# A change to a kernel

A Trainium2 kernel in raw Bass. Each change is traced through the code before it is run; then its result is given, and at the end why.

## The inputs

From the reference program:

~~~python
D_MODEL = 1024
BATCH = 1
SEQ = 1024
DEPTH = 2
N_MIXERS = 2
N_ATTN_LAYERS = (DEPTH + 1) // 2
N_MLSTM_LAYERS = DEPTH // 2
ATTN_HEADS = 16
ATTN_HEAD_DIM = D_MODEL // ATTN_HEADS
DILATION_PATTERNS = ((128, 1), (512, 4), (2048, 16))
N_GROUPS = len(DILATION_PATTERNS)
ATTN_GROUP_WIDTH = ATTN_HEADS * ATTN_HEAD_DIM
ATTN_IN_WIDTH = 3 * N_GROUPS * ATTN_GROUP_WIDTH
REL_BUCKETS = 32
REL_MAX_DISTANCE = 2048
MLSTM_HEADS = 4
MLSTM_V_DIM = D_MODEL // MLSTM_HEADS
MLSTM_QK_DIM = MLSTM_V_DIM // 2
MLSTM_CHUNK = 64
CONV_WIDTH = 4
MLSTM_QK_WIDTH = 2 * MLSTM_HEADS * MLSTM_QK_DIM
MLSTM_VW = MLSTM_HEADS * MLSTM_V_DIM
MLSTM_IN_WIDTH = MLSTM_QK_WIDTH + MLSTM_VW + D_MODEL + 2 * MLSTM_HEADS
D_FF = 4 * D_MODEL
EPS = 1e-6
kernel_name = "hybrid_dilated_attn_mlstm_trunk"
_drawn_inputs = setup_inputs
def setup_inputs(seed: int = 0) -> dict:
    key = jax.random.key(seed)
    ks = jax.random.split(key, 20)
    f32 = jnp.float32
    res_scale = (2.0 * DEPTH) ** -0.5
    nrm = lambda k, shape, sc: jax.random.normal(k, shape, f32) * sc
    f_bias = jnp.linspace(3.0, 6.0, MLSTM_HEADS, dtype=f32)
    gate_bias = jnp.concatenate([
        nrm(ks[9], (N_MLSTM_LAYERS, MLSTM_HEADS), 0.1),
        f_bias[None] + nrm(ks[10], (N_MLSTM_LAYERS, MLSTM_HEADS), 0.1)], axis=-1)
    return {
        "x": nrm(ks[0], (BATCH, SEQ, D_MODEL), 1.0),
        "mixer_norm": 1.0 + nrm(ks[1], (DEPTH, D_MODEL), 0.02),
        "mlp_norm": 1.0 + nrm(ks[2], (DEPTH, D_MODEL), 0.02),
        "rel_bias": nrm(ks[3], (REL_BUCKETS, N_GROUPS, ATTN_HEADS), 0.5),
        "attn_w_in": nrm(ks[4], (N_ATTN_LAYERS, D_MODEL, ATTN_IN_WIDTH), D_MODEL ** -0.5),
        "attn_q_gain": 1.0 + nrm(ks[5], (N_ATTN_LAYERS, N_GROUPS, ATTN_HEAD_DIM), 0.02),
        "attn_k_gain": 1.0 + nrm(ks[6], (N_ATTN_LAYERS, N_GROUPS, ATTN_HEAD_DIM), 0.02),
        "attn_w_out": nrm(ks[7], (N_ATTN_LAYERS, ATTN_GROUP_WIDTH, D_MODEL), ATTN_GROUP_WIDTH ** -0.5 * res_scale),
        "mlstm_w_in": nrm(ks[8], (N_MLSTM_LAYERS, D_MODEL, MLSTM_IN_WIDTH), D_MODEL ** -0.5),
        "mlstm_gate_bias": gate_bias,
        "mlstm_conv_w": nrm(ks[11], (N_MLSTM_LAYERS, CONV_WIDTH, MLSTM_QK_WIDTH), CONV_WIDTH ** -0.5),
        "mlstm_conv_b": nrm(ks[12], (N_MLSTM_LAYERS, MLSTM_QK_WIDTH), 0.02),
        "mlstm_out_gain": 1.0 + nrm(ks[13], (N_MLSTM_LAYERS, MLSTM_HEADS, MLSTM_V_DIM), 0.02),
        "mlstm_w_out": nrm(ks[14], (N_MLSTM_LAYERS, MLSTM_VW, D_MODEL), MLSTM_VW ** -0.5 * res_scale),
        "mlp_w_in": nrm(ks[15], (DEPTH, D_MODEL, D_FF), D_MODEL ** -0.5),
        "mlp_w_out": nrm(ks[16], (DEPTH, D_FF, D_MODEL), D_FF ** -0.5 * res_scale),
    }
def setup_inputs(seed=0):
    import zlib
    import numpy as np
    out = dict(_drawn_inputs(seed))
    spreads = {}
    factors = {'mixer_norm': 7.587,
     'mlp_norm': 3.364,
     'attn_q_gain': 8.0,
     'attn_k_gain': 8.0,
     'mlstm_conv_b': 200.0,
     'mlstm_out_gain': 186.36}
    for name, (base, spread) in spreads.items():
        noise = np.random.default_rng([zlib.crc32(name.encode()), seed]).standard_normal(out[name].shape)
        drawn = base * np.exp(spread * noise) if base else spread * noise
        out[name] = __import__('jax').numpy.asarray(drawn.astype(out[name].dtype))
    for name, factor in factors.items():
        out[name] = (out[name] * factor).astype(out[name].dtype)
    return out
~~~

## The kernel

This version passes the check below. Parts that the changes do not touch are left out, as marked.

~~~python
import math
from contextlib import ExitStack, contextmanager
import numpy as np
import concourse.bass as bass
from concourse import mybir
F32 = mybir.dt.float32
F32R = mybir.dt.float32r
ALU = mybir.AluOpType
ACT = mybir.ActivationFunctionType
AX = mybir.AxisListType
P = 128
DM = 1024
SEQ = 1024
KT = DM // P
TT = SEQ // P
HALF = 512
# ... lines 17 to 20 left out
HD = DM // HEADS
PAIRS = HEADS // 2
SECTIONS = PAIRS * NG
# ... lines 24 to 27 left out
MH = 4
DK = 128
DV = 256
CHUNKS = SEQ // P
# ... lines 32 to 48 left out
def split_matmul(pe, out, a_hi, a_lo, b_hi, b_lo, first, last):
    pe.matmul(out, a_hi, b_hi, start=first, stop=False)
    pe.matmul(out, a_hi, b_lo, start=False, stop=False)
    return pe.matmul(out, a_lo, b_hi, start=False, stop=last)
# ... lines 53 to 77 left out
def phase_semaphores(nc, prefix, earlier=()):
    made = list(earlier)
    def sem(name):
        made.append(nc.alloc_semaphore(name=prefix + name))
        return made[-1]
    yield sem
    nc.clear_and_free_semaphores(made)
    nc.all_engine_barrier()
# ... lines 86 to 92 left out
EARLY = KT // 2
# ... lines 94 to 96 left out
        sb = lambda n, s: ctx.enter_context(nc.sbuf_tensor(n, s, F32))
# ... lines 98 to 103 left out
        sb = lambda n, s, d=F32: ctx.enter_context(nc.sbuf_tensor(n, s, d, side="right"))
        self.w1 = sb("w1_hi", [P, KT, W3], F32R), sb("w1_lo", [P, KT, W3], F32R)
        self.raw = sb("raw", [P, 4, W3])
# ... lines 107 to 109 left out
        sb = lambda n, s, d: ctx.enter_context(nc.sbuf_tensor(n, s, d))
        self.w0 = sb("w0_hi", [P, KT, W3], F32R), sb("w0_lo", [P, KT, W3], F32R)
class FirstProjection:
    def __init__(self, nc, ctx, x_dram, xT, w_out, mlp_gain, mixer_gain):
        sb = lambda n, s, d=F32: ctx.enter_context(nc.sbuf_tensor(f"first_{n}", s, d))
        self.x_dram, self.xT, self.mlp_gain, self.mixer_gain = x_dram, xT, mlp_gain, mixer_gain
        self.sems = []
        self.stream = WeightStream(nc, ctx, self.sem_of(nc), "first", [w_out[n] for n in range(KT)])
        self.w7_hi, self.w7_lo = sb("w7_hi", [P, EARLY, P], F32R), sb("w7_lo", [P, EARLY, P], F32R)
        self.gain = sb("gain", [P, 2, KT])
        sb("gain_pad", [P, 112])
        self.w7_hi_done, self.w7_lo_done = self.sem_of(nc)("w7_hi_done"), self.sem_of(nc)("w7_lo_done")
    def sem_of(self, nc):
        def sem(name):
            self.sems.append(nc.alloc_semaphore(name="first_" + name))
            return self.sems[-1]
        return sem
    def load(self, sp, n):
        if 2 <= n < EARLY + 2:
            sp.wait_ge(self.w7_lo_done, n - 1)
        self.stream.load(sp, n)
    def high(self, act, n):
        raw = self.stream.raw[:, n % 2, (KT - 1) * P:KT * P]
        act.wait_ge(self.stream.raw_in[n % 2], 16 * (n // 2 + 1))
        act.copy(self.w7_hi[:, n, :], raw).then_inc(self.w7_hi_done, 1)
        act.copy(self.stream.hi[:, n % 2, :], self.stream.raw[:, n % 2, :]).then_inc(self.stream.hi_done, 1)
    def low(self, pool, n):
        raw = self.stream.raw[:, n % 2, (KT - 1) * P:KT * P]
        pool.wait_ge(self.w7_hi_done, n + 1)
        pool.tensor_tensor(self.w7_lo[:, n, :], raw, self.w7_hi[:, n, :].bitcast(F32), ALU.subtract).then_inc(self.w7_lo_done, 1)
        self.stream.low(pool, n)
def attention_phase(nc, ones, ident, buffers, first, banks, total, norm_gain, hT_hi, hT_lo, x_dram, x_rows, rel_bias, onehot, wqkv,
                    q_gain, k_gain, bias_dram, yT_dram):
    with ExitStack() as ctx:
        sb = lambda n, s, d=F32: ctx.enter_context(nc.sbuf_tensor(n, s, d))
        sem = ctx.enter_context(phase_semaphores(nc, "at_"))
        raw, sq, v_out = buffers.raw, buffers.sq, buffers.v_out
        w_hi, w_lo = (buffers.w0[0], buffers.w1[0]), (buffers.w0[1], buffers.w1[1])
# ... lines 148 to 184 left out
        part = sb("part", [64, NG, 2, 16])
        den = sb("den", [64, 2, 16])
        share = sb("share", [64, NG, 2, 16])
        ps_qk, ps_t, ps_s, ps_p, ps_o = banks[0:2], banks[3], banks[4:6], banks[6], banks[7]
        ps_bias = [ps_p, ps_o, ps_s[0]]
        stat_dram = nc.dram_tensor("stat_dram", [NG, 2, 2, SEQ], F32, kind="Internal").ap()
        v_dram = nc.dram_tensor("v_dram", [2, SEQ, P], F32, kind="Internal").ap()
# ... lines 192 to 198 left out
        squared, reduced, rs_done, qkn_done = sem("squared"), sem("reduced"), sem("rs_done"), sem("qkn_done")
# ... lines 200 to 217 left out
        y_in, y_hi_done, y_lo_done = [sem(f"y_in{k}") for k in range(KT - 1)], sem("y_hi_done"), sem("y_lo_done")
        piece_used, x_kept, gain_in = sem("piece_used"), sem("x_kept"), sem("gain_in")
        y_hi, y_lo = hT_hi, hT_lo
        block = ctx.enter_context(nc.Block())
# ... lines 222 to 383 left out
        def _(pe):
            def step(st, j):
                N = st
                T = TT * N + j
                U = T - TT
# ... lines 389 to 529 left out
        def _(act):
# ... lines 531 to 547 left out
            def step(st, j):
                N = st
                T = TT * N + j
                U = T - TT
# ... lines 552 to 655 left out
        def _(dve):
# ... lines 657 to 680 left out
            def step(st, j):
                N = st
                T = TT * N + j
                U = T - TT
# ... lines 685 to 845 left out
        def _(pool):
# ... lines 847 to 859 left out
            def step(st, j):
                N = st
                T = TT * N + j
                U = T - TT
# ... lines 864 to 882 left out
                if st == SECTIONS + 1 and j == 3:
                    first.low(pool, 2)
                if st == LAST_SUPER and j == 0:
                    first.low(pool, 3)
# ... lines 887 to 897 stand in the diff
        if n >= self.RAW:
            sp.wait_ge(self.lo_done, n - self.RAW + 1)
        sp.dma_start(self.raw[:, n % self.RAW, :], self.pieces[n]).then_inc(self.raw_in[n % self.RAW], 16)
    def high(self, act, n):
        if n >= len(self.pieces):
            return
        act.wait_ge(self.raw_in[n % self.RAW], 16 * (n // self.RAW + 1))
        if n >= self.begun + 2:
            done, value = self.done_at(n - 2)
            act.wait_ge(done, value)
        act.copy(self.hi[:, n % 2, :], self.raw[:, n % self.RAW, :]).then_inc(self.hi_done, 1)
    def low(self, pool, n):
        pool.wait_ge(self.hi_done, n + 1)
        pool.tensor_tensor(self.lo[:, n % 2, :], self.raw[:, n % self.RAW, :], self.hi[:, n % 2, :].bitcast(F32),
                           ALU.subtract).then_inc(self.lo_done, 1)
    def ready(self, pe, n):
        pe.wait_ge(self.lo_done, n + 1)
    def block(self, n, k):
        cols = slice(k * P, (k + 1) * P)
        return self.hi[:, n % 2, cols], self.lo[:, n % 2, cols]
    def row(self, n, kk):
        cols = slice(kk * HALF, (kk + 1) * HALF)
        return self.hi[:, n % 2, cols], self.lo[:, n % 2, cols]
CONV = 4
LINE_PAD = 24
PAD_COLS = SEQ + 56
QK_PIECES = 2 * MH
VO_CHUNKS = 4
VO_PIECES = 4 * VO_CHUNKS
# ... lines 927 to 932 stand in the diff
class CellPlan:
    def __init__(self, nc, ctx):
        sb = lambda n, s, d=F32: ctx.enter_context(nc.sbuf_tensor(f"plan_{n}", s, d))
        per_head = lambda n, d=F32: sb(n, [P, CHUNKS, MH], d)
        self.a, self.inter, self.floor = per_head("a"), per_head("inter"), per_head("floor")
        self.decay, self.key_w = per_head("decay"), per_head("key_w")
        self.row_hi, self.row_lo = per_head("row_hi", F32R), per_head("row_lo", F32R)
# ... lines 940 to 946 stand in the diff
        self.qk, self.v1, self.gates, self.plan, self.og_dram = qk, v1, gates, plan, og_dram
        self.gate_w, self.gate_bias, self.conv_w, self.conv_b = gate_w, gate_bias, conv_w, conv_b
        self.sig = sb("sig", [P, 2, HALF])
        self.a_turned, self.run_turned, self.top_turned = (sb(n, [CH, P]) for n in ("a_turned", "run_turned", "top_turned"))
        self.size, self.low, self.log_f = per_head("size"), per_head("low"), per_head("log_f")
# ... lines 952 to 955 left out
        self.upto, self.below = sb("upto", [P, P]), sb("below", [P, P])
# ... lines 957 to 961 left out
        self.cw = sb("cw", [P, QK_PIECES, CONV])
# ... lines 963 to 977 stand in the diff
            self.junk = sb("junk", [P, DV])
            self.r_den, self.sums = sb("r_den", [P, 2, MH]), sb("sums", [P, 2, MH])
            self.rms, self.factor, self.minus_half = sb("rms", [P, MH]), sb("factor", [P, MH]), sb("minus_half", [P, MH])
            sb("small_pad", [P, CELL_SMALL_PAD])
            self.W = sb("W", [P, 2, MH, P])
# ... lines 983 to 991 stand in the diff
        self.kw = rstd[:].rearrange("p (c h s) -> p c h s", c=2, h=MH)
# ... lines 993 to 999 stand in the diff
        self.kw_done, self.within, self.from_state, self.grown = sem("mc_kw_done"), sem("mc_within"), sem("mc_from_state"), sem("mc_grown")
# ... lines 1001 to 1009 stand in the diff
            sp.dma_start(self.og[:, c % 2, :], self.og_dram[c]).then_inc(self.og_in[c % 2], 16)
    def gpsimd(self, pool, products_done, products):
# ... lines 1012 to 1027 left out
        for c in range(CHUNKS + 1):
            if c + 3 < CHUNKS:
                if c >= 2:
                    pool.wait_ge(self.y_done, MH * (c - 1))
# ... lines 1032 to 1037 stand in the diff
                    pool.wait_ge(self.factored, c - 1)
                pool.tensor_tensor(self.rms[:], self.sums[:, (c - 1) % 2], self.minus_half[:], ALU.pow).then_inc(self.root, 1)
    def scalar(self, act):
# ... lines 1041 to 1047 left out
        def carry(c, h):
# ... lines 1049 to 1052 left out
            act.activation(self.carried[:, n % 2, :], self.ps_st[n % 2][:, 0:VW], ACT.Copy,
                           scale=self.plan.inter[:, c, h:h + 1]).then_inc(self.carried_done, 1)
        def square_sum(c, h):
# ... lines 1056 to 1060 left out
                act.wait_ge(self.summed, MH * c + h)
            act.activation(self.junk[:], self.num[:, c % 3, h, 0:DV], ACT.Square, scale=self.r_den[:, c % 2, h:h + 1],
# ... lines 1063 to 1070 stand in the diff
        key_weights(0, range(MH))
        key_weights(1, range(MH))
        for c in range(CHUNKS):
# ... lines 1074 to 1086 left out
            if c + 2 < CHUNKS:
                key_weights(c + 2, range(2, MH))
            if c >= 1:
# ... lines 1090 to 1095 stand in the diff
            keep_y(c, 0)
            keep_y(c, 1)
    def vector(self, dve):
# ... lines 1099 to 1111 left out
        def head(c, h):
            n = MH * c + h
            dve.wait_ge(self.carried_done, n + 1)
            dve.wait_ge(self.within, n + 1)
            if c >= 3:
                dve.wait_ge(self.y_done, n - 3 * MH + 1)
            dve.tensor_tensor(self.num[:, c % 3, h, :], self.ps_in[n % 2][:, 0:VW], self.carried[:, n % 2, :], ALU.add)\
                .then_inc(self.num_done, 1)
            dve.wait_ge(self.grown, n + 1)
            if c >= 1:
                dve.wait_ge(self.state_done, n - MH + 1)
            dve.scalar_tensor_tensor(self.state[:, h, :], self.state[:, h, :], self.plan.decay[:, c, h:h + 1], self.ps_d[:, 0:VW],
                                     ALU.mult, ALU.add).then_inc(self.state_done, 1)
# ... lines 1125 to 1138 left out
        def factors(c):
# ... lines 1140 to 1142 left out
            dve.tensor_tensor(self.factor[:], self.r_den[:, c % 2], self.rms[:], ALU.mult).then_inc(self.factored, 1)
        def outputs(c, heads):
            dve.wait_ge(self.factored, c + 1)
            dve.wait_ge(self.og_in[c % 2], 16 * (c // 2 + 1))
            for h in heads:
                if c >= 1:
# ... lines 1149 to 1154 stand in the diff
            weigh_keys(c)
        for c in range(CHUNKS):
            head(c, 0)
            if c >= 2:
                factors(c - 2)
                outputs(c - 2, (0, 1))
            head(c, 1)
# ... lines 1162 to 1167 stand in the diff
                weigh_scores(c + 2)
            if c >= 1:
# ... lines 1170 to 1180 stand in the diff
            if c >= 2:
                pe.wait_ge(self.W_done, c)
# ... lines 1183 to 1185 left out
            pe.matmul(self.ps_row[c][:], self.plan.ones[:], flat(self.spread_lo[:, c % 2]), start=False, stop=True).then_inc(self.rows_mm, 1)
        def scores(c):
            cols = slice(c * P, (c + 1) * P)
# ... lines 1189 to 1192 left out
            for h in range(MH):
                mm = pe.matmul(self.ps_s[:, h * P:(h + 1) * P], self.qk[:, MH + h, cols], self.qk[:, h, cols], start=True, stop=True)
            mm.then_inc(self.scored, 1)
        def keys(c):
# ... lines 1197 to 1204 stand in the diff
        def head(c, h):
            n = MH * c + h
            if n >= 2:
                pe.wait_ge(self.carried_done, n - 1)
            if c >= 1:
                pe.wait_ge(self.state_done, n - MH + 1)
            pe.matmul(self.ps_st[n % 2][:, 0:VW], self.qk[:, h, c * P:(c + 1) * P], self.state[:, h, :], start=True, stop=True)\
                .then_inc(self.from_state, 1)
            pe.wait_ge(self.W_done, c + 1)
            if n >= 2:
                pe.wait_ge(self.num_done, n - 1)
            else:
                pe.wait_ge(self.E_done, MH * (n + 1))
            pe.matmul(self.ps_in[n % 2][:, 0:VW], self.W[:, c % 2, h, :], self.v1[:, c, h, :], start=True, stop=True).then_inc(self.within, 1)
            pe.wait_ge(self.kw_done, c + 1)
            if n >= 1:
                pe.wait_ge(self.state_done, n)
# ... lines 1222 to 1234 stand in the diff
        bank_read(1)
# ... lines 1236 to 1238 left out
        bank_read(3)
# ... lines 1240 to 1279 stand in the diff
            for q in range(2 * KT):
# ... lines 1281 to 1302 left out
        for key in order:
            user_before[key] = users.get(bank_of[key])
# ... lines 1305 to 1311 stand in the diff
            return read_place[key] + 1
        def piece_done(n):
# ... lines 1314 to 1321 left out
            if v % 4 == 3:
                return tile_mm, TT * (v // 4 + 1)
            return product, len(order) + 3 * (v // 4) + v % 4 + 1
        pieces = [w_out[n] for n in range(KT)]
# ... lines 1326 to 1350 stand in the diff
        if mixes:
            cell.begin(sem, banks, total, rstd)
        block = ctx.enter_context(nc.Block())
# ... lines 1354 to 1361 left out
        def wait_h(pe, stage, k, half):
            m = 2 * k + half
            pe.wait_ge(h_lo_done, 2 * KT * stage + (m if stage else outs.index(m)) + 1)
        @block.sync
        def _(sp):
            def store_gates(c):
# ... lines 1368 to 1381 stand in the diff
                    sp.dma_start(mix.cb[:], mix.conv_b).then_inc(small_in, 16)
                    sp.dma_start(mix.g_raw[:], mix.gate_w).then_inc(small_in, 16)
# ... lines 1384 to 1389 stand in the diff
                store_gates(VO_CHUNKS - 1)
                for i in range(OG_SLOTS):
                    sp.wait_ge(og_out[i], 16 * len(range(i, TT * VO_CHUNKS // 2, OG_SLOTS)))
                cell.sync(sp)
            if out_dram is not None:
                for m in range(2 * KT):
                    d, half = final_output(1, m)
                    sp.wait_ge(freed, read(final_key(1, m)))
                    sp.dma_start(out_dram[d][:, half_cols(half)], xT[:, d, half_cols(half)]).then_inc(stored, 16)
# ... lines 1399 to 1405 stand in the diff
                stream.low(pool, MIX0 + 1)
                pool.wait_ge(freed, read(("mlp", FCH - 1, 2 * KT - 1, 1)))
                pool.memset(mix.padded[:, :, 0:CONV - 1], 0.0).then_inc(zeroed, 1)
                pool.memset(mix.v1[:, :, :, DV:VW], 1.0).then_inc(zeroed, 1)
                pool.memset(mix.upto[:], 1.0).then_inc(const_set, 1)
                pool.memset(mix.below[:], 0.0).then_inc(const_set, 1)
# ... lines 1412 to 1425 left out
        def _(act):
            def final_tile(stage, m):
                d, half = final_output(stage, m)
                cols = half_cols(half)
                count = 2 * KT * stage + m
                act.wait_ge(freed, read(final_key(stage, m)))
                act.activation(hT_hi[:, d, cols], xT[:, d, cols], ACT.Copy, scale=gain[:, stage, d:d + 1]).then_inc(h_hi_done, 1)
                if count >= 2:
                    act.wait_ge(x_summed, count - 1)
                act.activation(squares[:, m % 2], xT[:, d, cols], ACT.Square).then_inc(x_squared, 1)
# ... lines 1436 to 1442 left out
            if begun:
                stream.high(act, EARLY)
                stream.high(act, EARLY + 1)
                for m, i in enumerate(outs):
                    if i > PROJECTED and i % 2 == 1:
# ... lines 1448 to 1461 stand in the diff
                    if c == 0 and q == 0:
                        if not begun:
                            stream.high(act, n + 1)
                        roots(0)
                        stream.high(act, n + 2)
                    for half in range(2):
                        if half == 1 and n > MLP0:
                            stream.high(act, n + 2)
                        if q < KT:
                            m = 2 * KT * c + 2 * q + half
                            act.wait_ge(freed, read(("mlp", c, q, half)))
# ... lines 1473 to 1520 left out
        def _(dve):
# ... lines 1522 to 1543 left out
            def sum_tile(stage, m):
                d, half = final_output(stage, m)
                cols = half_cols(half)
# ... lines 1547 to 1549 left out
                dve.scalar_tensor_tensor(hT_lo[:, d, cols], xT[:, d, cols], gain[:, stage, d:d + 1],
                                         hT_hi[:, d, cols].bitcast(F32), ALU.mult, ALU.subtract).then_inc(h_lo_done, 1)
                dve.wait_ge(x_squared, count + 1)
                if d == 0:
                    dve.tensor_copy(total[:, cols], squares[:, m % 2]).then_inc(x_summed, 1)
                else:
# ... lines 1556 to 1566 stand in the diff
                if m >= 1:
                    sum_tile(0, m - 1)
            sum_tile(0, 2 * KT - 1)
            for c in range(FCH):
                for q in range(2 * KT):
                    if c == 0 and q == 0:
                        factors(0)
                    for half in range(2):
                        key = ("mlp", c, q, half)
                        cols = half_cols(half)
# ... lines 1577 to 1699 left out
            for m in range(TT * VO_CHUNKS // 2):
                c, t = divmod(m, TT)
                dve.wait_ge(tile_mm, m + 1)
# ... lines 1703 to 1708 stand in the diff
        def _(pe):
            def means(stage):
                pe.wait_ge(x_summed, 2 * KT * (stage + 1))
                for half in range(2):
                    key = ("mean", stage, half)
                    wait_bank(pe, key)
                    pe.matmul(bank(key)[:], ones[:], total[:, half_cols(half)], start=True, stop=True).then_inc(product, 1)
                if stage == 1:
                    key = ("mean", 1, 2)
                    wait_bank(pe, key)
                    for t in range(TT):
# ... lines 1720 to 1725 stand in the diff
                if begun and i < PROJECTED:
# ... lines 1727 to 1738 stand in the diff
            for c in range(FCH):
# ... lines 1740 to 1841 left out
def trunk(nc, xT_in, x_rows, mixer_gain, mlp_gain, rel_bias, onehot, wqkv, q_gain, k_gain, attn_wo, qk_pieces, vo_pieces,
# ... lines 1843 to 1845 left out
    og_dram = nc.dram_tensor("og_dram", [TT, P, DM], F32, kind="Internal").ap()
    with ExitStack() as ctx:
        ones = ctx.enter_context(nc.sbuf_tensor("ones", [P, P], F32))
        ident = ctx.enter_context(nc.sbuf_tensor("ident", [P, P], F32))
        ctx.enter_context(nc.sbuf_tensor("line_pad", [P, LINE_PAD], F32, side="right"))
        total = ctx.enter_context(nc.sbuf_tensor("total", [P, SEQ], F32, side="right"))
# ... lines 1852 to 1854 left out
        xT = ctx.enter_context(nc.sbuf_tensor("xT", [P, KT, SEQ], F32, side="right"))
        with ExitStack() as cell:
            gates = cell.enter_context(nc.sbuf_tensor("mlstm_gates", [P, TT, 2 * MH], F32))
            with ExitStack() as early:
# ... lines 1859 to 1870 stand in the diff
                banks = [dense.enter_context(nc.psum_tensor(n, [P, HALF], F32))
                         for n in ("ps_qk0", "ps_qk1", "ps_free", "ps_t", "ps_s0", "ps_s1", "ps_p", "ps_o")]
                attention_phase(nc, ones, ident, buffers, first, banks, total, mixer_gain[0], hid[0], hid[1], xT_in, x_rows, rel_bias, onehot,
                                wqkv, q_gain, k_gain, bias_dram, yT_dram)
# ... lines 1875 to 1890 stand in the diff
           mlstm_gate_bias, mlstm_conv_w, mlstm_conv_b, mlstm_out_gain, mlstm_w_out, mlp_w_in, mlp_w_out):
# ... lines 1892 to 1894 left out
    lay = np.ascontiguousarray
    w_in = mlstm_w_in[0]
    per_tile = lambda v: lay(v.reshape(-1, KT, P).transpose(0, 2, 1))
    arrays = {
# ... lines 1899 to 1901 left out
        "mlp_gain": per_tile(mlp_norm),
# ... lines 1903 to 1908 left out
        "qk_pieces": stationary_pieces(w_in[:, :DM]),
        "vo_pieces": lay(w_in[:, DM:3 * DM].reshape(4, 2, P, VO_CHUNKS, HALF).transpose(3, 0, 2, 1, 4)).reshape(VO_PIECES, P, DM),
        "gate_w": lay(w_in[:, 3 * DM:].reshape(KT, P, 2 * MH).transpose(1, 0, 2)),
# ... lines 1912 to 1918 stand in the diff
    }
# ... lines 1920 to 1926 left out
~~~

## The check

Each version is built for the chip and then run in the instruction-level simulator with its race detector on. The run must end, and the outputs must be finite and agree with the reference within bounds. A version can fail by a data race, a semaphore race, a deadlock, NaN or inf, wrong values, a read of memory that it has not written, or a refusal by the build. The simulator fills memory that was never written with NaN and refuses most reads of bytes that still belong to an earlier tile.

## Change 1, to the kernel above

~~~diff
--- before.py
+++ after.py
@@ -887,11 +887,11 @@
             run_supersteps(step)
 class WeightStream:
     RAW = 2
-    def __init__(self, nc, ctx, sem, name, pieces, done_at=None, begun=0):
-        self.pieces, self.done_at, self.begun = pieces, done_at, begun
-        self.raw = ctx.enter_context(nc.sbuf_tensor(f"{name}_raw", [P, self.RAW, DM], F32))
-        self.hi = ctx.enter_context(nc.sbuf_tensor(f"{name}_w_hi", [P, 2, DM], F32R))
-        self.lo = ctx.enter_context(nc.sbuf_tensor(f"{name}_w_lo", [P, 2, DM], F32R))
+    def __init__(self, nc, ctx, sem, name, pieces, side="left"):
+        self.pieces, self.done_at, self.begun = pieces, None, 0
+        self.raw = ctx.enter_context(nc.sbuf_tensor(f"{name}_raw", [P, self.RAW, DM], F32, side=side))
+        self.hi = ctx.enter_context(nc.sbuf_tensor(f"{name}_w_hi", [P, 2, DM], F32R, side=side))
+        self.lo = ctx.enter_context(nc.sbuf_tensor(f"{name}_w_lo", [P, 2, DM], F32R, side=side))
         self.raw_in = [sem(f"raw_in{i}") for i in range(self.RAW)]
         self.hi_done, self.lo_done = sem("w_hi_done"), sem("w_lo_done")
     def load(self, sp, n):
@@ -927,6 +927,7 @@
 VW = DV + 1
 OG_SLOTS = 6
 CELL_HOLD = 4480
+SECOND_GAP = 1920
 CELL_SMALL_PAD = 192
 def half_cols(half):
     return slice(half * HALF, (half + 1) * HALF)
@@ -940,7 +941,7 @@
         self.mask = sb("mask", [P, MH, P], F32R)
         self.ones, self.ident = sb("ones", [P, P], F32R), sb("ident", [P, P], F32R)
 class Mixer:
-    def __init__(self, nc, ctx, qk, v1, gates, plan, og_dram, gate_w, gate_bias, conv_w, conv_b):
+    def __init__(self, nc, ctx, qk, v1, gates, plan, og_dram, gate_w, gate_bias, conv_w, conv_b, out_gain):
         sb = lambda n, s, d=F32: ctx.enter_context(nc.sbuf_tensor(f"mi_{n}", s, d))
         per_head = lambda n: sb(n, [P, CHUNKS, MH])
         CH = CHUNKS * MH
@@ -963,15 +964,50 @@
         self.cb = sb("cb", [P, QK_PIECES])
         self.rcol = sb("rcol", [P, TT])
         self.gT = self.sig[0:2 * MH].rearrange("p a c -> p (a c)")
+        self.out_gain = out_gain
         self.og_slot = [self.sig[:, i, :] for i in range(2)]
         self.og_slot += [self.padded[:, i // 2, (i % 2) * HALF:(i % 2 + 1) * HALF] for i in range(4)]
         sb("pad", [P, 80])
+class SecondProjection:
+    SKIPPED = (0, 2)
+    def __init__(self, nc, w_out, mlp_gain):
+        self.mlp_gain = mlp_gain
+        self.sems = []
+        with ExitStack() as below:
+            right = lambda n, s, d=F32: below.enter_context(nc.sbuf_tensor(f"second_{n}", s, d, side="right"))
+            self.rstd = right("rstd", [P, SEQ])
+            self.hid_lo = right("hid_lo", [P, KT, SEQ], F32R)
+            right("hold", [P, 2 * SEQ])
+            self.stream = WeightStream(nc, below, self.sem_of(nc), "second", [w_out[n] for n in range(KT)], "right")
+        with ExitStack() as below:
+            left = lambda n, s, d=F32: below.enter_context(nc.sbuf_tensor(f"second_{n}", s, d))
+            self.hid_hi = left("hid_hi", [P, KT, SEQ], F32R)
+            self.hT_hi, self.hT_lo = left("hT_hi", [P, KT, SEQ], F32R), left("hT_lo", [P, KT, SEQ], F32R)
+            self.positive, self.squared = left("positive", [P, 2, HALF]), left("squared", [P, HALF])
+            self.squares = left("squares", [P, 2, HALF])
+            left("gap", [P, SECOND_GAP])
+            self.gain = left("gain", [P, 2, KT])
+        self.hid = self.hid_hi, self.hid_lo, self.positive, self.squared, self.squares
+        self.product, self.gain_in = self.sem_of(nc)("product"), self.sem_of(nc)("gain_in")
+    def sem_of(self, nc):
+        def sem(name):
+            self.sems.append(nc.alloc_semaphore(name="second_" + name))
+            return self.sems[-1]
+        return sem
+    def load_gain(self, sp):
+        sp.dma_start(self.gain[:, 0, :], self.mlp_gain).then_inc(self.gain_in, 16)
+    def project(self, pe, out, n, ks):
+        for k in ks:
+            w_hi, w_lo = self.stream.block(n, k)
+            mm = split_matmul(pe, out[:], w_hi, w_lo, self.hid_hi[:, k, 0:HALF], self.hid_lo[:, k, 0:HALF], k == 0, k == KT - 1)
+        return mm
 class MlstmCell:
-    def __init__(self, nc, ident, plan, qk, v1, og_dram):
-        self.ident, self.plan, self.qk, self.v1, self.og_dram = ident, plan, qk, v1, og_dram
+    def __init__(self, nc, ident, plan, qk, v1, og_dram, second):
+        self.ident, self.plan, self.qk, self.v1, self.og_dram, self.second = ident, plan, qk, v1, og_dram, second
         with ExitStack() as below:
             sb = lambda n, s, d=F32: below.enter_context(nc.sbuf_tensor(f"mc_{n}", s, d))
-            sb("hold", [P, CELL_HOLD])
+            sb("hold", [P, CELL_HOLD - 2 * DM])
+            self.og = sb("og", [P, 2, DM])
             self.spread_hi, self.spread_lo = sb("spread_hi", [P, 2, MH, P], F32R), sb("spread_lo", [P, 2, MH, P], F32R)
             self.num = sb("num", [P, 3, MH, VW])
             self.carried = sb("carried", [P, 2, VW])
@@ -983,9 +1019,7 @@
             self.y = sb("y", [P, DM])
         with ExitStack() as below:
             sb = lambda n, s: below.enter_context(nc.sbuf_tensor(f"mc_{n}", s, F32, side="right"))
-            sb("right_hold", [P, SEQ])
-            self.yT = sb("yT", [P, KT, SEQ])
-            self.og = sb("og", [P, 2, DM])
+            sb("right_hold", [P, (KT + 1) * SEQ])
             self.state = sb("state", [P, MH, VW])
     def begin(self, sem, banks, total, rstd):
         self.E = total[:].rearrange("p (c h s) -> p c h s", c=2, h=MH)
@@ -993,7 +1027,6 @@
         self.ps_in, self.ps_s, self.ps_k, self.ps_w = [banks[0], banks[3]], banks[1], banks[2], banks[4]
         self.ps_st, self.ps_d = [banks[5], banks[6]], banks[7]
         self.ps_row = [self.ps_in[0], self.ps_in[1]] + [self.ps_s] * (CHUNKS - 2)
-        self.ps_y = [self.ps_w, self.ps_k]
         self.og_in = [sem(f"mc_og_in{i}") for i in range(2)]
         self.built, self.spread_done, self.rows_mm = sem("mc_built"), sem("mc_spread_done"), sem("mc_rows_mm")
         self.E_done, self.scored, self.k_turned, self.W_done = sem("mc_E_done"), sem("mc_scored"), sem("mc_k_turned"), sem("mc_W_done")
@@ -1001,9 +1034,18 @@
         self.carried_done, self.num_done, self.state_done = sem("mc_carried_done"), sem("mc_num_done"), sem("mc_state_done")
         self.den_step, self.meaned, self.factored = sem("mc_den_step"), sem("mc_meaned"), sem("mc_factored")
         self.table, self.summed, self.root = sem("mc_table"), sem("mc_summed"), sem("mc_root")
-        self.y_done, self.y_turned, self.y_kept = sem("mc_y_done"), sem("mc_y_turned"), sem("mc_y_kept")
+        self.y_done, self.y_turned, self.y_kept, self.y_split = sem("mc_y_done"), sem("mc_y_turned"), sem("mc_y_kept"), sem("mc_y_split")
+    def ps_y(self, c, part):
+        return self.ps_k if part and c >= CHUNKS - 2 else self.ps_w
     def sync(self, sp):
         for c in range(CHUNKS):
+            if c == 2:
+                self.second.stream.load(sp, 0)
+                self.second.stream.load(sp, 1)
+                self.second.load_gain(sp)
+            if c == 5:
+                self.second.stream.load(sp, 2)
+                self.second.stream.load(sp, 3)
             if c >= 2:
                 sp.wait_ge(self.og_in[c % 2], 16 * (c // 2))
                 sp.wait_ge(self.y_done, MH * (c - 1))
@@ -1032,6 +1074,8 @@
                 else:
                     pool.wait_ge(self.num_done, MH * c + 2)
                 spread(c + 3)
+            if c < 2:
+                self.second.stream.low(pool, c)
             if c >= 1:
                 pool.wait_ge(self.meaned, c)
                 if c >= 2:
@@ -1063,8 +1107,8 @@
                            accum_out=self.sums[:, c % 2, h:h + 1]).then_inc(self.summed, 1)
         def keep_y(c, part):
             act.wait_ge(self.y_turned, 2 * c + part + 1)
-            act.copy(self.yT[:, 4 * part:4 * part + 4, c * P:(c + 1) * P],
-                     self.ps_y[part][:].rearrange("p (k t) -> p k t", k=4)).then_inc(self.y_kept, 1)
+            act.copy(self.second.hid_hi[:, 4 * part:4 * part + 4, c * P:(c + 1) * P],
+                     self.ps_y(c, part)[:].rearrange("p (k t) -> p k t", k=4)).then_inc(self.y_kept, 1)
         act.activation(self.junk[:, 0:1], self.plan.inter[:, 0, 0:1], ACT.Exp).then_inc(self.table, 1)
         act.wait_ge(self.table, 1)
         act.wait_ge(self.built, 3)
@@ -1090,6 +1134,8 @@
                 square_sum(c - 1, 3)
             if c >= 2:
                 keep_y(c - 2, 1)
+            else:
+                self.second.stream.high(act, c)
         for h in range(MH):
             square_sum(CHUNKS - 1, h)
         for c in range(CHUNKS - 2, CHUNKS):
@@ -1149,6 +1195,11 @@
                     dve.wait_ge(self.y_turned, 2 * c - 1 + h // 2)
                 dve.scalar_tensor_tensor(self.y[:, h * DV:(h + 1) * DV], self.num[:, c % 3, h, 0:DV], self.factor[:, h:h + 1],
                                          self.og[:, c % 2, h * DV:(h + 1) * DV], ALU.mult, ALU.mult).then_inc(self.y_done, 1)
+        def split_y(c, part):
+            dve.wait_ge(self.y_kept, 2 * c + part + 1)
+            rows, cols = slice(4 * part, 4 * part + 4), slice(c * P, (c + 1) * P)
+            dve.tensor_tensor(self.second.hid_lo[:, rows, cols], self.ps_y(c, part)[:].rearrange("p (k t) -> p k t", k=4),
+                              self.second.hid_hi[:, rows, cols].bitcast(F32), ALU.subtract).then_inc(self.y_split, 1)
         dve.wait_ge(self.built, 3)
         for c in range(2):
             weigh_scores(c)
@@ -1162,6 +1213,8 @@
             if c >= 2:
                 outputs(c - 2, (2, 3))
             head(c, 2)
+            if c >= 2:
+                split_y(c - 2, 0)
             head(c, 3)
             denominators(c)
             if c + 2 < CHUNKS:
@@ -1170,11 +1223,16 @@
                 mean_squares(c - 1)
             if c + 2 < CHUNKS:
                 weigh_keys(c + 2)
+            if c >= 2:
+                split_y(c - 2, 1)
         factors(CHUNKS - 2)
         outputs(CHUNKS - 2, range(MH))
         mean_squares(CHUNKS - 1)
         factors(CHUNKS - 1)
         outputs(CHUNKS - 1, range(MH))
+        for c in range(CHUNKS - 2, CHUNKS):
+            split_y(c, 0)
+            split_y(c, 1)
     def tensor(self, pe, bank_read):
         def rows(c):
             pe.wait_ge(self.spread_done, c + 1)
@@ -1197,8 +1255,6 @@
             cols = slice(c * P, (c + 1) * P)
             if c >= 1:
                 pe.wait_ge(self.kw_done, c)
-            if c >= 4:
-                pe.wait_ge(self.y_kept, 2 * (c - 4) + 2)
             for h in range(MH):
                 mm = pe.transpose(self.ps_k[:, h * P:(h + 1) * P], self.qk[:, MH + h, cols], self.ident[:])
             mm.then_inc(self.k_turned, 1)
@@ -1222,13 +1278,15 @@
             pe.matmul(self.ps_d[:, 0:VW], self.kw[:, c % 2, h, :], self.v1[:, c, h, :], start=True, stop=True).then_inc(self.grown, 1)
         def turn_y(c, part):
             pe.wait_ge(self.y_done, MH * c + 2 * part + 2)
-            if part == 1:
-                pe.wait_ge(self.kw_done, min(c + 4, CHUNKS))
-            if c:
-                pe.wait_ge(self.y_kept, 2 * (c - 1) + part + 1)
+            if part and c == CHUNKS - 2:
+                pe.wait_ge(self.kw_done, CHUNKS)
+            elif part and c == CHUNKS - 1:
+                pe.wait_ge(self.y_split, 2 * c)
+            elif c or part:
+                pe.wait_ge(self.y_split, 2 * c + part - (c == CHUNKS - 1))
             for j in range(4):
                 f = 4 * part + j
-                mm = pe.transpose(self.ps_y[part][:, j * P:(j + 1) * P], self.y[:, f * P:(f + 1) * P], self.ident[:])
+                mm = pe.transpose(self.ps_y(c, part)[:, j * P:(j + 1) * P], self.y[:, f * P:(f + 1) * P], self.ident[:])
             mm.then_inc(self.y_turned, 1)
         bank_read(0)
         rows(0)
@@ -1240,40 +1298,51 @@
         rows(1)
         pe.wait_ge(self.built, 3)
         bank_read(7)
-        for c in range(CHUNKS + 2):
+        for c in range(CHUNKS):
             if c + 1 < CHUNKS:
                 scores(c + 1)
                 keys(c + 1)
-            if c < CHUNKS:
-                head(c, 0)
+            head(c, 0)
             if c + 2 < CHUNKS:
                 rows(c + 2)
-            if c < CHUNKS:
-                head(c, 1)
+            head(c, 1)
             if c >= 2:
                 turn_y(c - 2, 0)
-            if c < CHUNKS:
-                head(c, 2)
-                head(c, 3)
+            head(c, 2)
+            head(c, 3)
             if c >= 2:
                 turn_y(c - 2, 1)
+        second = self.second
+        pe.wait_ge(self.y_split, CHUNKS)
+        second.stream.ready(pe, 0)
+        pe.wait_ge(self.W_done, CHUNKS)
+        second.project(pe, self.ps_s, 0, range(KT)).then_inc(second.product, 1)
+        turn_y(CHUNKS - 2, 0)
+        turn_y(CHUNKS - 2, 1)
+        second.stream.ready(pe, 1)
+        pe.wait_ge(self.num_done, MH * CHUNKS)
+        second.project(pe, self.ps_in[0], 1, range(KT // 2))
+        turn_y(CHUNKS - 1, 0)
+        turn_y(CHUNKS - 1, 1)
+        second.project(pe, self.ps_in[0], 1, range(KT // 2, KT)).then_inc(second.product, 1)
 def hidden_buffers(nc, ctx, name):
     sb = lambda n, s, d=F32: ctx.enter_context(nc.sbuf_tensor(f"{name}_{n}", s, d))
     return (sb("hid_hi", [P, KT, SEQ], F32R), sb("hid_lo", [P, KT, SEQ], F32R), sb("positive", [P, 2, HALF]),
             sb("squared", [P, HALF]), sb("squares", [P, 2, HALF]))
-def dense_block(nc, name, xT, total, rstd, ones, ident, hT_hi, hT_lo, hid, w_out, yT, first, banks, y_gain,
+def dense_block(nc, name, xT, total, rstd, ones, ident, hT_hi, hT_lo, hid, w_out, first, second, banks,
                 w1, w2, mlp_gain, vo_qk_pieces, mix, cell, out_dram):
     with ExitStack() as ctx:
         sb = lambda n, s, d=F32: ctx.enter_context(nc.sbuf_tensor(f"{name}_{n}", s, d))
         begun = first is not None
-        sem = ctx.enter_context(phase_semaphores(nc, f"{name}_", first.sems if begun else ()))
+        lead = first if begun else second
+        sem = ctx.enter_context(phase_semaphores(nc, f"{name}_", lead.sems))
         mixes = mix is not None
         plan = mix.plan if mixes else None
         CH = CHUNKS * MH
         flat = lambda t: t[:].rearrange("p c h -> p (c h)")
         MLP0 = KT
         MIX0 = KT + 2 * KT * FCH
-        outs = (0, 1, 2, 3, 8, 4, 9, 5, 10, 6, 11, 7, 12, 13, 14, 15) if begun else tuple(range(2 * KT))
+        outs = (0, 1, 2, 3, 8, 4, 9, 5, 10, 6, 11, 7, 12, 13, 14, 15) if begun else (0, 2, 1, 3) + tuple(range(4, 2 * KT))
         order = [("out", i // 2, i % 2) for i in outs]
         reads = list(order)
         for c in range(FCH):
@@ -1305,7 +1374,8 @@
             users[bank_of[key]] = key
         read_place = {key: i for i, key in enumerate(reads)}
         last_key = order[-1]
-        product, freed, tile_mm = sem("product"), sem("freed"), sem("tile_mm")
+        product = sem("product") if begun else second.product
+        freed, tile_mm = sem("freed"), sem("tile_mm")
         def produced(key):
             return place[key] + 1
         def read(key):
@@ -1326,25 +1396,20 @@
         pieces += [w1[c, q] if q < KT else w2[c, q - KT] for c in range(FCH) for q in range(2 * KT)]
         pieces += vo_qk_pieces
         hid_hi, hid_lo, positive, squared, squares = hid
+        stream, gain, ps = lead.stream, lead.gain, banks
+        stream.pieces, stream.done_at = pieces, piece_done
         if begun:
-            stream, gain, ps = first.stream, first.gain, banks
-            stream.pieces, stream.done_at, stream.begun = pieces, piece_done, EARLY
-        else:
-            stream = WeightStream(nc, ctx, sem, name, pieces, piece_done)
-            gain = sb("gain", [P, 2, KT])
-            y_gain_sb = sb("y_gain", [P, KT])
-            ps = [ctx.enter_context(nc.psum_tensor(f"{name}_ps{i}", [P, HALF], F32)) for i in range(8)]
+            stream.begun = EARLY
+        gain_in = sem("gain_in") if begun else second.gain_in
         def bank(key):
             return ps[bank_of[key]]
-        gain_in = sem("gain_in")
-        y_hi_done, y_lo_done = sem("y_hi_done"), sem("y_lo_done")
         x_squared, x_summed, h_hi_done, h_lo_done = sem("x_squared"), sem("x_summed"), sem("h_hi_done"), sem("h_lo_done")
         root_done, rstd_done = sem("root_done"), sem("rstd_done")
         hid_squared, hid_hi_done, hid_lo_done = sem("hid_squared"), sem("hid_hi_done"), sem("hid_lo_done")
         stored = sem("stored")
         small_in, zeroed, g_hi_done, g_lo_done = sem("small_in"), sem("zeroed"), sem("g_hi_done"), sem("g_lo_done")
         conved, silu_done, q_scaled = sem("conved"), sem("silu_done"), sem("q_scaled")
-        v_done, sig_done = sem("v_done"), sem("sig_done")
+        v_done, sig_done, out_gain_in, gained = sem("v_done"), sem("sig_done"), sem("out_gain_in"), sem("gained")
         const_set, gate_size, gate_lut, log_f_done = sem("const_set"), sem("gate_size"), sem("gate_lut"), sem("log_f_done")
         a_done, run_done, chain, plan_ready, plan_exps = sem("a_done"), sem("run_done"), sem("chain"), sem("plan_ready"), sem("plan_exps")
         og_out = [sem(f"og_out{i}") for i in range(OG_SLOTS)] if mixes else None
@@ -1368,14 +1433,9 @@
                 for t in range(TT):
                     m = TT * (c - VO_CHUNKS // 2) + t
                     slot = m % OG_SLOTS
-                    sp.wait_ge(sig_done, m + 1)
+                    sp.wait_ge(gained, m + 1)
                     sp.dma_start(mix.og_dram[t, :, half_cols(c - VO_CHUNKS // 2)], mix.og_slot[slot]).then_inc(og_out[slot], 16)
-            if not begun:
-                stream.load(sp, 0)
-                sp.dma_start(gain[:, 0, :], mlp_gain).then_inc(gain_in, 16)
-                sp.dma_start(y_gain_sb[:], y_gain).then_inc(gain_in, 16)
-                stream.load(sp, 1)
-            for n in range(EARLY + 2 if begun else 2, len(pieces)):
+            for n in range(EARLY + 2 if begun else 4, len(pieces)):
                 if mixes and n == MIX0 - 2:
                     sp.wait_ge(product, produced(("mlp", FCH - 1, KT - 1, 1)))
                     sp.dma_start(mix.cw[:], mix.conv_w).then_inc(small_in, 16)
@@ -1384,6 +1444,9 @@
                     sp.dma_start(mix.gb[:], mix.gate_bias.to_broadcast([P, 2 * MH])).then_inc(small_in, 16)
                 stream.load(sp, n)
                 v = n - MIX0 - QK_PIECES
+                if v == 2:
+                    sp.wait_ge(silu_done, 1)
+                    sp.dma_start(cell.y[:], mix.out_gain.to_broadcast([P, DM])).then_inc(out_gain_in, 16)
                 if v % 4 == 1 and VO_CHUNKS // 2 < v // 4 < VO_CHUNKS:
                     store_gates(v // 4 - 1)
             if mixes:
@@ -1399,7 +1462,7 @@
                 sp.wait_ge(stored, 16 * 2 * KT)
         @block.gpsimd
         def _(pool):
-            for n in range(EARLY if begun else 0, MIX0):
+            for n in range(EARLY if begun else 2, MIX0):
                 stream.low(pool, n)
             if mixes:
                 stream.low(pool, MIX0)
@@ -1448,14 +1511,11 @@
                         stream.high(act, i // 2 + 2)
                     final_tile(0, m)
             else:
-                stream.high(act, 0)
-                act.wait_ge(gain_in, 32)
-                for k in range(KT):
-                    act.activation(hid_hi[:, k, :], yT[:, k, :], ACT.Copy, scale=y_gain_sb[:, k:k + 1]).then_inc(y_hi_done, 1)
-                for n in range(KT):
-                    stream.high(act, n + 1)
-                    for half in range(2):
-                        final_tile(0, 2 * n + half)
+                act.wait_ge(gain_in, 16)
+                for m, i in enumerate(outs):
+                    if i > 1 and i % 2 == 1:
+                        stream.high(act, i // 2 + 1)
+                    final_tile(0, m)
             for c in range(FCH):
                 for q in range(2 * KT):
                     n = MLP0 + 2 * KT * c + q
@@ -1556,11 +1616,7 @@
                     dve.wait_ge(x_summed, count if again else count - 1)
                     dve.tensor_tensor(total[:, cols], total[:, cols], squares[:, m % 2], ALU.add).then_inc(x_summed, 1)
             if not begun:
-                dve.wait_ge(gain_in, 32)
-                for k in range(KT):
-                    dve.wait_ge(y_hi_done, k + 1)
-                    dve.scalar_tensor_tensor(hid_lo[:, k, :], yT[:, k, :], y_gain_sb[:, k:k + 1], hid_hi[:, k, :].bitcast(F32),
-                                             ALU.mult, ALU.subtract).then_inc(y_lo_done, 1)
+                dve.wait_ge(gain_in, 16)
             for m in range(2 * KT):
                 d, half = final_output(0, m)
                 add_to_x(("out", d, half), d, half, None)
@@ -1703,6 +1759,11 @@
                 dve.tensor_scalar(mix.v1[:, t, 2 * c:2 * c + 2, 0:DV], ps[t][:].rearrange("p (h d) -> p h d", d=DV),
                                   mix.rcol[:, t:t + 1], None, ALU.mult).then_inc(v_done, 1)
             dve.wait_ge(v_done, TT * VO_CHUNKS // 2)
+            dve.wait_ge(out_gain_in, 16)
+            for m in range(TT * VO_CHUNKS // 2):
+                slot = mix.og_slot[m % OG_SLOTS]
+                dve.wait_ge(sig_done, m + 1)
+                dve.tensor_tensor(slot, slot, cell.y[:, half_cols(m // TT)], ALU.mult).then_inc(gained, 1)
             dve.wait_ge(plan_exps, 4)
             cell.vector(dve)
         @block.tensor
@@ -1720,6 +1781,8 @@
                         mm = pe.matmul(bank(key)[:, t:t + 1], total[:, t * P:(t + 1) * P], ones[:, 0:1], start=True, stop=True)
                     mm.then_inc(product, 1)
             for i in outs:
+                if not begun and i in second.SKIPPED:
+                    continue
                 n, half = divmod(i, 2)
                 key = ("out", n, half)
                 cols = half_cols(half)
@@ -1727,12 +1790,10 @@
                     mm = split_matmul(pe, bank(key)[:], first.w7_hi[:, n, :], first.w7_lo[:, n, :],
                                       hid_hi[:, KT - 1, cols], hid_lo[:, KT - 1, cols], False, True)
                 else:
-                    if half == 0:
+                    if half == 0 or not begun:
                         stream.ready(pe, n)
                     wait_bank(pe, key)
                     for k in range(KT):
-                        if not begun and i == 0:
-                            pe.wait_ge(y_lo_done, k + 1)
                         w_hi, w_lo = stream.block(n, k)
                         mm = split_matmul(pe, bank(key)[:], w_hi, w_lo, hid_hi[:, k, cols], hid_lo[:, k, cols], k == 0, k == KT - 1)
                 mm.then_inc(product, 1)
@@ -1859,12 +1920,13 @@
                 hid = hidden_buffers(nc, early, "first")
             with ExitStack() as below:
                 buffers.below_first(nc, below)
+            second = SecondProjection(nc, mlstm_wo, mlp_gain[1])
             qk = cell.enter_context(nc.sbuf_tensor("mlstm_qk", [P, QK_PIECES, SEQ], F32))
             v1 = cell.enter_context(nc.sbuf_tensor("mlstm_v1", [P, TT, MH, VW], F32))
             plan = CellPlan(nc, cell)
             with ExitStack() as dense:
-                mlstm = MlstmCell(nc, ident, plan, qk, v1, og_dram)
-                mix = Mixer(nc, dense, qk, v1, gates, plan, og_dram, gate_w, gate_bias, conv_w, conv_b)
+                mlstm = MlstmCell(nc, ident, plan, qk, v1, og_dram, second)
+                mix = Mixer(nc, dense, qk, v1, gates, plan, og_dram, gate_w, gate_bias, conv_w, conv_b, out_gain)
                 with ExitStack() as below:
                     buffers.below_stream(nc, below)
                 first = FirstProjection(nc, dense, xT_in, xT, attn_wo, mlp_gain[0], mixer_gain[1])
@@ -1875,16 +1937,12 @@
                 rstd = dense.enter_context(nc.sbuf_tensor("first_rstd", [P, SEQ], F32, side="right"))
                 hT_lo = dense.enter_context(nc.sbuf_tensor("first_hT_lo", [P, KT, SEQ], F32R, side="right"))
                 hT_hi = dense.enter_context(nc.sbuf_tensor("first_hT_hi", [P, KT, SEQ], F32R, side="right"))
-                dense_block(nc, "first", xT, total, rstd, ones, ident, hT_hi, hT_lo, hid, attn_wo, None, first, banks, None,
+                dense_block(nc, "first", xT, total, rstd, ones, ident, hT_hi, hT_lo, hid, attn_wo, first, None, banks,
                             w1[0], w2[0], mlp_gain[0],
                             [qk_pieces[n] for n in range(QK_PIECES)] + [vo_pieces[n] for n in range(VO_PIECES)], mix, mlstm, None)
-        hT_lo = ctx.enter_context(nc.sbuf_tensor("second_hT_lo", [P, KT, SEQ], F32R, side="right"))
-        hT_hi = ctx.enter_context(nc.sbuf_tensor("second_hT_hi", [P, KT, SEQ], F32R, side="right"))
-        rstd = ctx.enter_context(nc.sbuf_tensor("second_rstd", [P, SEQ], F32, side="right"))
-        ctx.enter_context(nc.sbuf_tensor("second_lead", [P, 64], F32))
-        hid = hidden_buffers(nc, ctx, "second")
-        dense_block(nc, "second", xT, total, rstd, ones, ident, hT_hi, hT_lo, hid, mlstm_wo, mlstm.yT, None, None, out_gain,
-                    w1[1], w2[1], mlp_gain[1], [], None, None, out)
+                banks = [mlstm.ps_s, mlstm.ps_st[0], mlstm.ps_in[0], mlstm.ps_st[1], mlstm.ps_in[1], mlstm.ps_k, mlstm.ps_w, mlstm.ps_d]
+                dense_block(nc, "second", xT, total, second.rstd, ones, ident, second.hT_hi, second.hT_lo, second.hid, mlstm_wo, None, second,
+                            banks, w1[1], w2[1], mlp_gain[1], [], None, None, out)
 def stationary_pieces(w):
     return np.ascontiguousarray(w.reshape(KT, P, KT, P).transpose(2, 1, 0, 3)).reshape(KT, P, DM)
 def kernel(x, mixer_norm, mlp_norm, rel_bias, attn_w_in, attn_q_gain, attn_k_gain, attn_w_out, mlstm_w_in,
@@ -1912,7 +1970,7 @@
         "gate_bias": lay(mlstm_gate_bias),
         "conv_w": lay(mlstm_conv_w[0].reshape(CONV, KT, P).transpose(2, 1, 0)),
         "conv_b": lay(mlstm_conv_b[0].reshape(KT, P).T),
-        "out_gain": lay(mlstm_out_gain[0].reshape(KT, P).T),
+        "out_gain": lay(mlstm_out_gain),
         "mlstm_wo": stationary_pieces(mlstm_w_out[0]),
         "w1": lay(mlp_w_in.reshape(depth, KT, P, FCH, KT, P).transpose(0, 3, 4, 2, 1, 5)).reshape(depth, FCH, KT, P, DM),
         "w2": lay(mlp_w_out.reshape(depth, FCH, KT, P, KT, P).transpose(0, 1, 4, 3, 2, 5)).reshape(depth, FCH, KT, P, DM),
~~~

### Trace

1. Hunks in order.
- `WeightStream` gains `side`; `pieces`, `done_at` and `begun` are set later.
- `SECOND_GAP = 1920` is new; `Mixer` keeps `out_gain`.
- `SecondProjection` is new: right `rstd`, `hid_lo`, `hold` and stream; left `hid_hi`, `hT_hi`, `hT_lo`, `positive`, `squared`, `squares`, `gap`, `gain`.
- `MlstmCell`: `og` moves left inside the old hold; `yT` goes; `ps_y` becomes a function of (c, part).
- `sync` adds loads 0 to 3 and `load_gain`; pool and ACT add `low` and `high`; `keep_y` writes `hid_hi`.
- DVE adds `split_y`; PE `turn_y` waits on `y_split`; three `project` calls run at the tail.
- `dense_block`: the second block uses existing banks and skips outs 0 and 2; `out_gain` is loaded into `cell.y` and multiplied into the gate slots, counted by `gained`.

2. Bank reuse by `turn_y`. `split_y(c, part)` leaves `y_split` at 2c+part+1. For c=0, part 1 the wait is 1, the split of (0,0). For c=3, part 0 it is 6, the split of (2,1). For (6,1) the bank is `ps_k` and the wait is `kw_done` 8, its last reader. For (7,0) the wait is 14-1=13, the split of (6,0), the previous `ps_w` user. For (7,1) it is 14, the split of (6,1). The removed `y_kept` wait in `keys` guarded `ps_k`, which y no longer uses before the tail. Each split waits for its own `y_kept`, so ACT and DVE reads are both covered.

3. Can the new waits form a cycle? At c=2, DVE runs `head(2,0)`, `outputs(0,(0,1))`, `head(2,1)`, `outputs(0,(2,3))`, `head(2,2)`, `split_y(0,0)`. PE's `turn_y(0,0)` comes after `head(2,1)` and needs `y_done` 2, already issued by then. PE's `turn_y(0,1)` needs `y_split` 1, which follows `head(2,2)`; DVE does `weigh_scores(4)` only after that. The position of `keep_y(c-2, 0)` on ACT is left out, so nothing rests on it; the printed waits show no cycle.

4. Early projection. `project(..., 0, range(KT))` reads columns 0:512, chunks 0 to 3; `y_split` 8 is the split of (3,1). `ps_s` is free at `W_done` 8. Piece 0 comes from SP's load at c=2, before that trip's waits, so ACT's `high(act, 0)` is fed. Loads 2 and 3 wait for `lo_done` 1 and 2, produced by pool at c=0 and c=1.

5. `hid_hi` over `qk`. Both start right after `gates` and have 8 x 1024 columns, so they coincide. `keep_y(c)` writes chunk c columns after `y_turned`, which follows PE's reads of chunk c in `scores`, `keys` and `head`. Later chunks read other columns. This aliasing is sound.

6. Right side, columns below `xT`. Second: `rstd` 0..1024, `hid_lo` ..9216, `hold` ..11264, raw ..13312, hi ..15360, lo ..17408. The first phase has `rstd` ..1024, `hT_lo` ..9216, `hT_hi` ..17408. `state` stands at 9216..10244, inside `hold`. SP reaches the load of piece 0 only after `gained` 16, hence `sig_done` 16, hence the gate matmuls that read `hT_hi`. The stream does not meet `state`.

7. Left side: where is `second.gain`? Counted in fp32 columns from the end of `gates`: `hid_hi`, `hT_hi`, `hT_lo` give 24576; `positive` 1024, `squared` 512 and `squares` 1024 give 27136; `gap` 1920 gives 29056. So `gain` is [29056, 29072). The base of `MlstmCell` is `qk` 8192 + `v1` 8x4x257 = 8224 + plan 7x32 + 512 + 128 + 128 = 992, that is 17408. Relative to that base, `gain` is at 11648.

8. What does the cell hold at 11648? Hold plus `og` = 2432 + 2048 = 4480; spreads 2048 give 6528; `num` 3084 gives 9612; `carried` 514 gives 10126; `junk` 256 gives 10382; `r_den` and `sums` 16 give 10398; three small tensors 12 give 10410; `small_pad` 192 gives 10602; `W` 1024 gives 11626; `y` is [11626, 12650). With each size rounded to 32 bytes, `num` takes 3088, `carried` 520 and the small ones 24, so `y` is [11648, 12672). By either count, `gain` lies inside the first 256 columns of `y`. The line numbers show no tensor omitted between `carried` and `y`.

9. Does anything order the accesses? SP at c=2 runs `self.second.load_gain(sp)`, a DMA into `gain[:, 0, :]`, before `sp.wait_ge(self.y_done, ...)`. DVE writes `self.y[:, 0:256]` in `outputs(0, (0, 1))`, having waited for `factored` and `og_in[0]`. `og_in[0]` belongs to a separate, earlier DMA. `gain_in` is awaited only in the second block. Neither side waits for the other, and the Trainium skill's page on DMA bandwidth and descriptors says that a DMA's data is known to have landed only at its full semaphore count. So the gain DMA and the DVE write to the same eight columns race. Later chunks overwrite the gain again, so `final_tile` in the second block would also scale by values of y.

10. `out_gain` into `cell.y` at v=2: all `gained` increments precede SP's c=2 on SP's own waits, so the multiply by `cell.y` is ordered before the gain DMA. Whether `og` at 2432..4480 meets live mixer temporaries depends on omitted lines; nothing rests on it.

11. Weighing. The bank rotation, the early projection and the `qk` aliasing close. The placement of `second.gain` on `cell.y` does not: an unordered DMA write against a DVE write, present on every schedule and met in chunk 0's outputs, before the wrong gain is used. The forecast is a data race, with wrong values behind it.

Verdict before the run: it fails with a data race (chance of passing: 6 in 100).

### Result

The version was refused by the build.

~~~text
ValueError: Cannot broadcast to fewer dimensions
  line 1982, in kernel: trunk(nc, **args, out=out)
  line 1940, in trunk: dense_block(nc, "first", xT, total, rstd, ones, ident, hT_hi, hT_lo, hid, attn_wo, first, None, banks,
  line 1430, in dense_block: @block.sync
  line 1449, in _: sp.dma_start(cell.y[:], mix.out_gain.to_broadcast([P, DM])).then_inc(out_gain_in, 16)
~~~

## Trying a fix

The message names `mix.out_gain.to_broadcast([P, DM])`, line 1449. `mlstm_out_gain` is drawn as (N_MLSTM_LAYERS, MLSTM_HEADS, MLSTM_V_DIM), that is 1 x 4 x 256. The change made the argument `lay(mlstm_out_gain)`, which keeps three dimensions, while the target has two. `gate_bias`, broadcast likewise, is 1 x 8 and passes. The repair has to supply one row of 1024 in head-major order, the order of the columns of `y`; reshaping to (1, DM) in `arrays` does so without touching the DMA. The build stops before the fault of step 9, where `second.gain` lies on `cell.y`. Its 16 columns move to the end of the right `hold`: that spans 9216 to 11264, and `state` ends at 10244. The later stream keeps its place, and the gap is no longer needed.

~~~diff
--- before.py
+++ after.py
@@ -928,5 +928,4 @@
 OG_SLOTS = 6
 CELL_HOLD = 4480
-SECOND_GAP = 1920
 CELL_SMALL_PAD = 192
 def half_cols(half):
@@ -978,5 +977,6 @@
             self.rstd = right("rstd", [P, SEQ])
             self.hid_lo = right("hid_lo", [P, KT, SEQ], F32R)
-            right("hold", [P, 2 * SEQ])
+            right("hold", [P, 2 * SEQ - 2 * KT])
+            self.gain = right("gain", [P, 2, KT])
             self.stream = WeightStream(nc, below, self.sem_of(nc), "second", [w_out[n] for n in range(KT)], "right")
         with ExitStack() as below:
@@ -986,6 +986,4 @@
             self.positive, self.squared = left("positive", [P, 2, HALF]), left("squared", [P, HALF])
             self.squares = left("squares", [P, 2, HALF])
-            left("gap", [P, SECOND_GAP])
-            self.gain = left("gain", [P, 2, KT])
         self.hid = self.hid_hi, self.hid_lo, self.positive, self.squared, self.squares
         self.product, self.gain_in = self.sem_of(nc)("product"), self.sem_of(nc)("gain_in")
@@ -1971,5 +1969,5 @@
         "conv_w": lay(mlstm_conv_w[0].reshape(CONV, KT, P).transpose(2, 1, 0)),
         "conv_b": lay(mlstm_conv_b[0].reshape(KT, P).T),
-        "out_gain": lay(mlstm_out_gain),
+        "out_gain": lay(mlstm_out_gain.reshape(1, DM)),
         "mlstm_wo": stationary_pieces(mlstm_w_out[0]),
         "w1": lay(mlp_w_in.reshape(depth, KT, P, FCH, KT, P).transpose(0, 3, 4, 2, 1, 5)).reshape(depth, FCH, KT, P, DM),
~~~

The array becomes 1 x 1024, the same form as the accepted `gate_bias`, so the broadcast builds. The gain now occupies columns 11248 to 11264, clear of `state` and of the stream; its DMA still follows `gained` 16, hence the gate matmuls that read `hT_hi` there. The open risks are unprinted: `og` at 2432 over mixer temporaries, and the bank rotation of the second block. These leave the outcome somewhat better than even. Chance of passing: 58 in 100.

The patched version passed the check.

The run confirms that the patched version builds and passes; it was not run on a chip. The reshape cures the broadcast. Moving `gain` takes away the overlap with `cell.y`, but the two edits ran together and the race was never reported, so that part rests on the recount. It gives up the left placement and `SECOND_GAP`, and no overlap of work. No further place to mend shows.

## Why change 1 failed

The case turns on a dimension count made while the sync block of the first `dense_block` is traced: a broadcast may expand an operand, but may not lower its number of dimensions. The rule comes from the message. Before the change `lay(mlstm_out_gain[0].reshape(KT, P).T)` dropped the layer axis and was loaded without a broadcast, so the rule did not come into play for this array.

The second fault, which no run reported, falls under another rule: a DMA and an engine write to the same bytes must be ordered, and here no wait orders them. Before the change the gain tensor was allocated inside the second block and loaded there, after the cell had ended.

On a chip. The build refuses this version, so no program exists and nothing reaches a chip.

The trace in hindsight. Step 10 visited the faulty DMA but checked only its order against the gain DMA, and took the source shape as fitting. Step 11 then ranked a race first, although a build refusal precedes any run.

The recount of steps 7 and 8 holds with rounding: `second.gain` and `y` both start at 11648. The missing wait of step 9 is real in the printed code, but no run reported it. The patched version lacks this overlap: `gain` lies on the right at 9216 + 2032 = 11248 up to 11264, clear of `state`, which ends at 10244.

The trace also passed over the changed `stream.high` calls in the second block. They cover pieces 2 to 8, and the next call takes 9, so none is missed.

To carry over. When a change feeds a host array to a new `to_broadcast`, write out the array's full shape from the input definitions, leading layer axis included, and compare its number of dimensions with the target's before tracing any ordering.
